# A change to a kernel

A Trainium2 kernel in raw Bass. Each change is traced through the code before it is run; then its result is given, and at the end why.

## The inputs

From the reference program:

~~~python
D_MODEL = 1024
BATCH = 1
SEQ = 512
DEPTH = 2
N_ATTN_HEADS = 8
HEAD_DIM = 64
ATTN_WIDTH = N_ATTN_HEADS * HEAD_DIM
LRU_WIDTH = D_MODEL // 2
LRU_BLOCKS = 8
LRU_BLOCK = LRU_WIDTH // LRU_BLOCKS
LRU_CONV = 4
LRU_C = 8.0
CONV_WIDTH = D_MODEL // 2
CONV_KERNEL = 31
MOBA_BLOCK = 256
MOBA_TOPK = 3
MOBA_QCHUNK = 64
IDX_HEADS = 8
IDX_DIM = 64
DSA_TOPK_MAX = 256
DSA_QCHUNK = 128
REL_BUCKETS = 32
REL_MAX_EXACT = REL_BUCKETS // 2
REL_MAX_DIST = 128
D_FF = 2816
EPS = 1e-6
NEG = -1e30
EVEN_SPLITS = (LRU_WIDTH, LRU_WIDTH, ATTN_WIDTH, ATTN_WIDTH, ATTN_WIDTH)
ODD_SPLITS = (2 * CONV_WIDTH, ATTN_WIDTH, ATTN_WIDTH, ATTN_WIDTH, IDX_HEADS * IDX_DIM, IDX_DIM, IDX_HEADS)
kernel_name = 'hybrid_rglru_moba_conformer_dsa_macaron'
~~~

The reference program's inputs, by name, type and shape:

~~~text
x: float32 [1, 512, 1024]
rel_bias: float32 [32, 8]
ffn1_norm: float32 [2, 1024]
ffn1_w_gate: float32 [2, 1024, 2816]
ffn1_w_up: float32 [2, 1024, 2816]
ffn1_w_down: float32 [2, 2816, 1024]
mix_norm: float32 [2, 1024]
ffn2_norm: float32 [2, 1024]
ffn2_w_gate: float32 [2, 1024, 2816]
ffn2_w_up: float32 [2, 1024, 2816]
ffn2_w_down: float32 [2, 2816, 1024]
ev_w_in: float32 [1, 1024, 2560]
ev_conv_w: float32 [1, 4, 512]
ev_conv_b: float32 [1, 512]
ev_ra_w: float32 [1, 8, 64, 64]
ev_ra_b: float32 [1, 512]
ev_ix_w: float32 [1, 8, 64, 64]
ev_ix_b: float32 [1, 512]
ev_lambda: float32 [1, 512]
ev_q_norm: float32 [1, 64]
ev_k_norm: float32 [1, 64]
ev_w_out: float32 [1, 1024, 1024]
od_w_in: float32 [1, 1024, 3144]
od_dw_w: float32 [1, 31, 512]
od_dw_b: float32 [1, 512]
od_ln_g: float32 [1, 512]
od_ln_b: float32 [1, 512]
od_q_norm: float32 [1, 64]
od_k_norm: float32 [1, 64]
od_w_out: float32 [1, 1024, 1024]
~~~

## The kernel

This version passes the check below. Parts that the changes do not touch are left out, as marked.

~~~python
from contextlib import ExitStack
import numpy as np
import concourse.bass as bass
from concourse import mybir
F32 = mybir.dt.float32
F32R = mybir.dt.float32r
ALU = mybir.AluOpType
ACT = mybir.ActivationFunctionType
AX_X = mybir.AxisListType.X
ds = bass.ds
P = 128
T = 512
TT = T // P
D = 1024
# ... lines 15 to 29 left out
LRU_C = 8.0
# ... lines 31 to 56 left out
EVEN_UNITS = 4 * EVEN_IN + OUT_UNITS
ODD_FIRST = IDX_IN + GLU_IN + CONV_UNITS[0]
ODD_BASE = [ODD_FIRST + sum(ODD_IN[:i]) for i in range(5)]
ODD_UNITS = ODD_BASE[4] + OUT_UNITS
PHASES = ("ffn", "even", "ffn", "ffn", "odd", "ffn")
PHASE_UNITS = {"ffn": FFN_UNITS, "even": EVEN_UNITS, "odd": ODD_UNITS}
UNIT_BASE = [sum(PHASE_UNITS[p] for p in PHASES[:i]) for i in range(len(PHASES) + 1)]
NUNITS = UNIT_BASE[-1]
ODD_START = UNIT_BASE[PHASES.index("odd")]
ODD_END = ODD_START + ODD_UNITS
ODD_RAW = 3
ODD_SLOT = (1, 2, 0)
def in_odd(n):
    return type(n) is int and ODD_START <= n < ODD_END
def odd_before(slot):
    return sum(m % RAW == slot for m in range(ODD_START, ODD_END))
X_UPDATES = {"ffn": len(GROUPS) * KT, "even": 0, "odd": 0}
X_BASE = [sum(X_UPDATES[p] for p in PHASES[:i]) for i in range(len(PHASES) + 1)]
LATE_BASE = [sum(SPLIT_TILES - 1 for p in PHASES[:i] if p in LATE) for i in range(len(PHASES) + 1)]
FFN_BASE = [FT * PHASES[:i].count("ffn") for i in range(len(PHASES) + 1)]
VEC_SIZES = (("norm", len(PHASES) * KT), ("conv_w", 4 * TAPS), ("conv_b", 4), ("ra_b", 4), ("ix_b", 4),
             ("lam", 4), ("ev_q", 1), ("ev_k", 1), ("dw_w", 4 * DW_TAPS), ("dw_b", 4), ("ln_g", 4),
             ("ln_b", 4), ("od_q", 1), ("od_k", 1))
COL = {}
NVEC = 0
for _name, _n in VEC_SIZES:
    COL[_name] = NVEC
    NVEC += _n
def build(nc, xt_in, w_stream, vec_in, bd_in, relb_in, onehot_in, ident_in, out):
    with ExitStack() as ctx:
        top = [(nc.sbuf_base + 31) // 32 * 32]
        def sb(name, shape, dt=F32, at=None):
            size = int(np.prod(shape[1:])) * 4
            if at is None:
                at, top[0] = top[0], top[0] + (size + 31) // 32 * 32
            return nc.alloc_sbuf_tensor_at(name, shape, dt, offset=at)
        def sem(name):
            return ctx.enter_context(nc.semaphore(name))
        xt = sb("xt", [P, KT * T])
        xs_hi = sb("xs_hi", [P, KT, T], F32R)
        xs_lo = sb("xs_lo", [P, KT, T], F32R)
        raw = sb("raw", [P, RAW, UNIT])
        w_lo_3rd = sb("w_lo_3rd", [P, UNIT], F32R, at=top[0] - 4 * UNIT)
        w_hi = sb("w_hi", [P, 2, UNIT], F32R)
        w_lo = sb("w_lo", [P, 2, UNIT], F32R)
        a_hi = sb("a_hi", [P, 8 * T], F32R)
        gelu_1_at = top[0] + 7 * T * 4
        a_lo = sb("a_lo", [P, 8 * T], F32R)
        vec = sb("vec", [P, NVEC])
        ident = sb("ident", [P, P])
        ones = sb("ones", [P, P])
        small = sb("small", [P, 8])
        rcol = sb("rcol", [P, TT])
        rstd = sb("rstd", [P, T])
        half = sb("half", [P, T])
        t0 = sb("t0", [P, T])
        t1 = sb("t1", [P, T])
        t2 = sb("t2", [P, T])
        sqb = sb("sqb", [P, 2, T])
        acc = sb("acc", [P, T])
# ... lines 117 to 122 stand in the diff
        q_hi = sb("q_hi", [P, 2, T], F32R)
        q_lo = sb("q_lo", [P, 2, T], F32R)
        k_hi = sb("k_hi", [P, 2, T], F32R)
        k_lo = sb("k_lo", [P, 2, T], F32R)
        v_hi = sb("v_hi", [P, 2, TT, 3 * HD], F32R)
        v_lo = sb("v_lo", [P, 2, TT, 3 * HD], F32R)
        hstd = sb("hstd", [P, 16])
        hinv = sb("hinv", [P, 2, 16])
        probs = sb("probs", [P, 2, T])
        negmax = sb("negmax", [P, 4])
        rowsum = sb("rowsum", [P, 4])
        rowinv = sb("rowinv", [P, 4])
        pt_hi = sb("pt_hi", [P, 14, P], F32R)
        pt_lo = sb("pt_lo", [P, 14, P], F32R)
        shared = top[0]
        bdr_hi = sb("bdr_hi", [P, 2, 4, P], F32R)
        bdr_lo = sb("bdr_lo", [P, 2, 4, P], F32R)
        xc_hi = sb("xc_hi", [P, T], F32R)
        xc_lo = sb("xc_lo", [P, T], F32R)
        xr_pad = sb("xr_pad", [P, T + TAPS])[:, :]
        xc = sb("xc", [P, T])[:, :]
        gelu = [sb("gelu_0", [P, T])[:, :], sb("gelu_1", [P, T], at=gelu_1_at)[:, :]]
        ra = sb("ra", [P, T])[:, :]
        ri = sb("ri", [P, T])[:, :]
        hh = sb("hh", [P, T])[:, :]
        even_more = [acc[:, :], sb("row_3", [P, T])[:, :]]
        even_top = top[0]
        top[0] = shared
        causal = sb("causal", [P, P])[:, :]
        isc = sb("isc", [P, P * (2 + 3 + 4)])[:, :]
        top8 = sb("top8", [P, 8])[:, :]
        wi = sb("wi", [P, TT * HEADS])[:, :]
        relu = [probs[:, 0, :], probs[:, 1, :]]
        c_pad = [sb(f"c_pad{j}", [P, T + DW_TAPS - 1])[:, :] for j in range(4)]
        cv = [sb(f"cv{j}", [P, T])[:, :] for j in range(4)]
        probs_more = sb("probs_more", [P, 2, T], at=top[0])
        ki_hi = sb("ki_hi", [P, T], F32R)
        ki_lo = sb("ki_lo", [P, T], F32R)
        branch_sum = c_pad[0][:, 0:T]
        branch_inv = c_pad[1][:, 0:T]
        branch_diag = c_pad[2][:, 0:T]
        squares = [c[:, 0:T] for c in c_pad]
        odd_top = top[0]
        top[0] = shared + 2 * 4 * UNIT
        table = sb("table", [HEADS, SKEW])[:, :]
        relb = sb("relb", [BUCKETS, HEADS])[:, :]
        onehot = sb("onehot", [BUCKETS, T])[:, :]
        bd_raw = sb("bd_raw", [P, UNIT])[:, :]
        assert max(even_top, odd_top, top[0]) <= nc.sbuf_usable_end, (even_top, odd_top)
        skew = nc.dram_tensor("skew", [HEADS, P, SKEW], F32).ap()
        ps_s = ctx.enter_context(nc.psum_tensor("ps_s", [P, 2, T], F32))
        ps_t = ctx.enter_context(nc.psum_tensor("ps_t", [P, 2, T], F32))
        ps_unit = ctx.enter_context(nc.psum_tensor("ps_unit", [P, 2, T], F32))
        ps_misc = ctx.enter_context(nc.psum_tensor("ps_misc", [P, T], F32))
        ps_y = ctx.enter_context(nc.psum_tensor("ps_y", [P, T], F32))
        w_landed = [sem(f"w_landed{s}") for s in range(RAW)]
        w_hi_done = sem("w_hi_done")
        w_lo_done = sem("w_lo_done")
        odd_landed = [sem(f"odd_landed{s}") for s in range(ODD_RAW)]
        minus_hi_done = sem("minus_hi_done")
# ... lines 183 to 243 left out
        sig_r_done = sem("sig_r_done")
        sig_i_done = sem("sig_i_done")
        tanh_done = sem("tanh_done")
        decay_done = sem("decay_done")
        sqa_done = sem("sqa_done")
        ix_done = sem("ix_done")
        mult2_done = sem("mult2_done")
        mult_done = sem("mult_done")
# ... lines 252 to 256 left out
        sp_done = sem("sp_done")
        sp_inv_done = sem("sp_inv_done")
        spe_done = sem("spe_done")
# ... lines 260 to 327 left out
        def gate_bank(j, which):
            return ps_misc[:, :] if (j, which) == (3, 1) else ps_y[:, :]
# ... lines 330 to 335 left out
        def gain(col, d):
            return vec[:, ds(COL[col] + d, 1)]
# ... lines 338 to 343 left out
                sp.dma_start(xt_tile(d), xt_in[d]).then_inc(x_landed[d], 16)
                if d == 3:
                    load(1, 1)
            for n in range(2, RAW):
                load(n, n)
            sp.dma_start(ident[:, :], ident_in).then_inc(c_landed, 16)
            sp.dma_start(relb, relb_in).then_inc(c_landed, 16)
            sp.dma_start(onehot, onehot_in).then_inc(c_landed, 16)
            sp.dma_start(bd_raw, bd_in).then_inc(c_landed, 16)
            def odd_used(n):
                k = n - ODD_START
                sp.wait_ge(w_hi_done, n + 1)
                sp.wait_ge(lo_landed[k % ODD_RAW], 16 * (k // ODD_RAW + 1))
            def odd_load(n):
                k, slot = n - ODD_START, ODD_SLOT[(n - ODD_START) % ODD_RAW]
                if k < ODD_RAW:
                    sp.wait_ge(w_lo_done, max(m for m in range(ODD_START) if m % RAW == slot) + 1)
                else:
                    odd_used(n - ODD_RAW)
                sp.dma_start(raw[:, slot, :], w_stream[n]).then_inc(odd_landed[k % ODD_RAW], 16)
            with sp.Fori(1, ODD_START // RAW) as i:
                for s in range(RAW):
                    sp.wait_ge(w_lo_done, i * RAW + (s - RAW + 1))
                    load(i * RAW + s, s)
            for n in range(ODD_START // RAW * RAW, ODD_START):
                sp.wait_ge(w_lo_done, n - RAW + 1)
                load(n, n % RAW)
            for n in range(ODD_START, ODD_END):
                odd_load(n)
            for n in range(ODD_END, ODD_END + RAW):
                users = [m for m in range(ODD_START, ODD_END) if ODD_SLOT[(m - ODD_START) % ODD_RAW] == n % RAW]
                if users:
                    odd_used(users[-1])
                else:
                    sp.wait_ge(unit_done, max(m for m in range(ODD_START, ODD_END) if (m - ODD_START) % ODD_RAW == 0) + 1)
                load(n, n % RAW)
            after = -(-(ODD_END + RAW) // RAW)
            for n in range(ODD_END + RAW, after * RAW):
                sp.wait_ge(w_lo_done, n - RAW + 1 - ODD_UNITS)
                load(n, n % RAW)
            with sp.Fori(after, NUNITS // RAW) as i:
                for s in range(RAW):
                    sp.wait_ge(w_lo_done, i * RAW + (s - RAW + 1 - ODD_UNITS))
                    load(i * RAW + s, s)
            for n in range(NUNITS // RAW * RAW, NUNITS):
                sp.wait_ge(w_lo_done, n - RAW + 1 - ODD_UNITS)
                load(n, n % RAW)
            for d in range(KT):
                sp.wait_ge(x_added, X_BASE[-1] - KT + d + 1)
                sp.dma_start(out[d], xt_tile(d)).then_inc(stored, 16)
            sp.wait_ge(stored, 16 * KT)
        @block.gpsimd
        def _(pool):
            def constant(n, out, value):
                nc.gpsimd.memset(out, value).then_inc(const_done, 1)
                pool.wait_ge(const_done, n)
            sp_count = [0]
            def sp_step(ins):
                sp_count[0] += 1
                ins.then_inc(sp_done, 1)
# ... lines 404 to 409 stand in the diff
                pool.wait_ge(sp_inv_done, 1)
                sp_step(nc.gpsimd.tensor_tensor(z, z, e, ALU.mult))
                sp_step(nc.gpsimd.tensor_tensor(z2, z, z, ALU.mult))
                sp_step(nc.gpsimd.tensor_scalar(p, z2, 1.0 / 17, 1.0 / 15, ALU.mult, ALU.add))
                for c in (13, 11, 9, 7, 5, 3, 1):
                    sp_step(nc.gpsimd.tensor_tensor(p, p, z2, ALU.mult))
                    sp_step(nc.gpsimd.tensor_scalar(p, p, 1.0 / c, None, ALU.add))
                sp_step(nc.gpsimd.tensor_tensor(p, p, z, ALU.mult))
# ... lines 418 to 425 stand in the diff
            constant(4, head_sel[:, :], 0.0)
            for h in range(2):
                constant(5 + h, head_sel[h * HD:(h + 1) * HD, h:h + 1], 1.0)
            for b, buf in enumerate((v_hi, v_lo)):
                for par in range(2):
                    constant(7 + 2 * b + par, buf[:, par, :, HD:2 * HD].bitcast(F32), 0.0)
            pool.wait_ge(vec_landed, 16)
            for c, name in enumerate(("ev_q", "od_q")):
                nc.gpsimd.tensor_scalar(gq8[:, c:c + 1], gain(name, 0), HD ** -0.5, None, ALU.mult).then_inc(gq_done, 1)
            pool.wait_ge(gq_done, 2)
            softplus()
            pool.wait_ge(bd_hi_done, 1)
            nc.gpsimd.tensor_tensor(bdr_lo[:, :, :, :].rearrange("p a b c -> p (a b c)"), bd_raw,
                                    bdr_hi[:, :, :, :].rearrange("p a b c -> p (a b c)").bitcast(F32), ALU.subtract).then_inc(bd_lo_done, 1)
            def add_raw(n):
                k = n - ODD_START
                pool.wait_ge(minus_hi_done, k + 1)
                pool.dma_start(odd_lo(n), raw[:, ODD_SLOT[k % ODD_RAW], :], accum_op=ALU.add).then_inc(lo_landed[k % ODD_RAW], 16)
            if "odd" in PHASES:
                for n in range(ODD_START, ODD_START + 3):
                    add_raw(n)
                pool.wait_ge(unit_done, UNIT_BASE[PHASES.index("odd")])
                pool.wait_ge(unit_read, UNIT_BASE[PHASES.index("odd")])
                nc.gpsimd.memset(causal, 0.0).then_inc(causal_done, 1)
                pool.wait_ge(causal_done, 1)
                nc.gpsimd.affine_select(out=causal, in_=causal, compare_op=ALU.is_ge, fill=NEG, base=0,
                                        pattern=[[-1, P]], channel_multiplier=1).then_inc(causal_done, 1)
                for n in range(ODD_START + 3, ODD_END):
                    add_raw(n)
        @block.tensor
        def _(pe):
            def product(ps, lhs_hi, lhs_lo, rhs_hi, rhs_lo, first, last):
                pe.matmul(ps, lhs_hi, rhs_hi, start=first, stop=False)
                pe.matmul(ps, lhs_hi, rhs_lo, start=False, stop=False)
                return pe.matmul(ps, lhs_lo, rhs_hi, start=False, stop=last)
            lo_of_unit = [None]
            after_odd = [0]
            def start_unit(n, is_first=False):
                if in_odd(n):
                    k = n - ODD_START
                    pe.wait_ge(w_hi_done, n + 1)
                    pe.wait_ge(lo_landed[k % ODD_RAW], 16 * (k // ODD_RAW + 1))
                    lo_of_unit[0] = odd_lo(n)
                else:
                    pe.wait_ge(w_lo_done, n + (1 - after_odd[0]))
                    lo_of_unit[0] = None
                if not is_first:
                    pe.wait_ge(unit_read, n - 1)
            def blocks(s, ks, rhs_hi, rhs_lo, nk=KT, wait=None):
                lo = w_lo[:, s, :] if lo_of_unit[0] is None else lo_of_unit[0]
                for k in ks:
                    if wait:
                        wait(k)
                    w = slice(k * P, (k + 1) * P)
                    mm = product(ps_unit[:, s, :], w_hi[:, s, w], lo[:, w], rhs_hi(k), rhs_lo(k),
                                 k == 0, k == nk - 1)
                return mm
            def of_x(hi):
                return (lambda k: xs_hi[:, k, :]) if hi else (lambda k: xs_lo[:, k, :])
            def of_a(hi):
# ... lines 486 to 571 left out
            def weigh(a, half):
                pe.wait_ge(pt_lo_done, 8 * a + 4 * half + 4)
                if half == 0 and a < 4:
                    pe.wait_ge(sig_i_done, a + 1)
                elif half == 0:
                    pe.wait_ge(y_lo_done, a)
                for h in range(2):
                    for j in range(2 * half + 2):
                        w = slice(h * HD, h * HD + P)
                        at = turned_at(h, 2 * half) + j
                        if j < 2 * half + 1:
                            step = turned_at(h, 2 * half + 1) - turned_at(h, 2 * half)
                            b, t = slice(at, at + step + 1, step), 2 * half
                        else:
                            b, t = slice(turned_at(h, j) + j, turned_at(h, j) + j + 1), j
                        mm = product(ps_y[:, t * P:(2 * half + 2) * P], v_hi[:, a % 2, j, w], v_lo[:, a % 2, j, w],
                                     pt_hi[:, b, :], pt_lo[:, b, :], h == 0 and j == 0, h == 1 and j == 2 * half + 1)
# ... lines 589 to 601 left out
            def lru_gate(j, which):
                if which == 0:
# ... lines 604 to 607 left out
                elif j < 3:
                    pe.wait_ge(sig_r_done, j + 1)
                else:
                    pe.wait_ge(kn_done, 4)
                product(gate_bank(j, which), bdr_hi[:, which, j, :], bdr_lo[:, which, j, :], xc_hi[:, :], xc_lo[:, :],
                        True, True).then_inc(gate_r_done if which == 0 else gate_i_done, 1)
# ... lines 614 to 790 left out
        def _(act):
            def minus_hi(n):
# ... lines 793 to 795 left out
                act.activation(odd_lo(n), raw[:, ODD_SLOT[k % ODD_RAW], :], ACT.Copy, scale=-1.0).then_inc(minus_hi_done, 1)
# ... lines 797 to 818 left out
            def split_x(i, d):
                act.activation(xs_hi[:, d, :], xt_tile(d), ACT.Copy, scale=gain("norm", i * KT + d)).then_inc(x_hi_done, 1)
# ... lines 821 to 823 left out
            def norm_std(i):
                act.wait_ge(ssq_done, i + 1)
                act.activation(small[:, 1:1 + TT], ps_misc[:, 0:TT], ACT.Sqrt, bias=small[:, 0:1],
                               scale=1.0 / D).then_inc(std_done, 1)
# ... lines 828 to 868 left out
            def q_high(a):
                if a >= 2:
                    act.wait_ge(score_done, 8 * (a - 1))
                act.activation(q_hi[:, a % 2, :], t0[:, :], ACT.Copy, scale=gq8[:, a // 4:a // 4 + 1]).then_inc(q_hi_done, 1)
            def head_std(a):
                act.wait_ge(hssq_done, a + 1)
                if a:
                    act.wait_ge(hinv_done, a)
                act.activation(hstd[:, :], ps_misc[:, 0:16], ACT.Sqrt, bias=small[:, 0:1], scale=1.0 / HD).then_inc(hstd_done, 1)
            def v_high(a):
                act.wait_ge(vt_done, a + 1)
                if a >= 2:
                    act.wait_ge(pv_done, 2 * (a - 1))
                v = ps_misc[:, :].rearrange("p (t f) -> p t f", f=P)
                for h in range(2):
                    ins = act.activation(v_hi[:, a % 2, :, 2 * h * HD:2 * h * HD + HD], v[:, :, h * HD:(h + 1) * HD], ACT.Copy)
                ins.then_inc(v_hi_done, 1)
            def k_high(a):
                act.wait_ge(kn_done, a + 1)
                if a >= 2:
                    act.wait_ge(score_done, 8 * (a - 1))
                act.activation(k_hi[:, a % 2, :], t1[:, :], ACT.Copy).then_inc(k_hi_done, 1)
            def scale_scores(a, r):
                R, c, n = 8 * a + r, r, (r // 2 + 1) * P
                if on_dve(a, r):
                    return
                act.wait_ge(score_done, R + 1)
                act.wait_ge(hinv_done, a + 1)
                if R >= 4:
                    act.wait_ge(turned_done, R - 3)
                act.activation(row_of(a, R)[:, 0:n], ps_s[:, R % 2, 0:n], ACT.Copy,
                               scale=hinv[:, a % 2, c:c + 1]).then_inc(scaled_q_done, 1)
            def exp(a, r):
                R, n = 8 * a + r, (r // 2 + 1) * P
                act.wait_ge(biased_done, R + 1)
                p = row_of(a, R)[:, 0:n]
                act.activation(p, p, ACT.Exp, scale=-1.0, bias=negmax[:, R % 4:R % 4 + 1], accum_out=rowsum[:, R % 4:R % 4 + 1]).then_inc(exp_done, 1)
            def pt_high(a, r):
                R, n = 8 * a + r, r // 2 + 1
                at = turned_at(r % 2, r // 2)
                act.wait_ge(turned_done, R + 1)
                act.activation(pt_hi[:, at:at + n, :],
                               ps_t[:, R % 2, 0:n * P].rearrange("p (j t) -> p j t", t=P), ACT.Copy).then_inc(pt_hi_done, 1)
            def y_high(a):
                act.wait_ge(pv_done, 2 * (a + 1))
                act.activation(a_hi[:, (4 + a % 4) * T:(5 + a % 4) * T], ps_y[:, :], ACT.Copy).then_inc(y_hi_done, 1)
            def attend(a, p, first):
                if p == 0 and not first:
                    y_high(a - 1)
                if p < 4:
                    scale_scores(a, 2 * p)
                    scale_scores(a, 2 * p + 1)
                for r in (2 * p - 2, 2 * p - 1):
                    if r >= 0:
                        pt_high(a, r)
                if p < 4:
                    exp(a, 2 * p)
                    exp(a, 2 * p + 1)
            def pair_in(a, u, n):
                if u == 0:
                    square_q(a, n, 0)
                    q_high(a)
                if u == 1:
                    square_q(a, n, 1)
                if u == 2 and a == 7:
                    head_std(a)
                if u == 3:
# ... lines 936 to 945 stand in the diff
                loads[0] += 1
# ... lines 947 to 960 stand in the diff
            def lru_high(j):
                act.wait_ge(ly_done, j + 1)
                act.activation(a_hi[:, j * T:(j + 1) * T], hh, ACT.Copy).then_inc(l_hi_done, 1)
            def lru(j, u):
                if 0 <= j < 3:
                    if u == 1:
                        lru_decay(j)
                    if u == 2:
                        lru_root(j)
                    if u == 3:
                        gate_gelu(j)
                        load_table(ACT.Exp)
                    if u == (4 if j == 2 else 3):
                        lru_high(j)
                if j < 2 and u == 4:
                    conv_high_part(j + 1)
            def conv_high_part(j):
                act.wait_ge(conv_done, 4 * (j + 1))
                act.activation(xc_hi[:, :], xc, ACT.Copy).then_inc(xc_hi_done, 1)
            def last_lru(u):
# ... lines 981 to 989 stand in the diff
                    lru_root(3)
            def prepare(step):
                if step == 0:
                    act.activation(bdr_hi[:, :, :, :].rearrange("p a b c -> p (a b c)"), bd_raw, ACT.Copy).then_inc(bd_hi_done, 1)
                    act.wait_ge(table_mm, 1)
                    act.activation(table[:, 0:T], ps_y[0:HEADS, :], ACT.Copy).then_inc(table_done, 1)
                    act.wait_ge(table_done, 1)
                    act.dma_start(skew, table.rearrange("h (o y) -> h o y", o=1).to_broadcast([HEADS, P, SKEW])).then_inc(skewed, 16)
                if step == 1:
                    act.wait_ge(skewed, 16)
                    act.dma_start(bias_t[:, :, :], skew.rearrange("h p y -> h (p y)")[:, P - 1:P - 1 + P * (SKEW - 1)].rearrange(
                        "h (p y) -> p h y", y=SKEW - 1)[:, :, 0:T]).then_inc(bias_landed, 16)
            def mix_out(i, a):
                n = out_base(i)
                for u in range(5):
                    attend(a, u, False)
                    if PHASES[i] == "even" and u in (0, 2, 3):
                        last_lru(u)
                    if PHASES[i] == "even" and u == 4:
                        gate_gelu(3)
                    if u < SPLIT_TILES - (PHASES[i] == "even"):
                        m = n + u + 2
                        split_hi(m, m % RAW, m % 2)
                    if PHASES[i] == "even" and u == 1:
                        last_lru(u)
                if PHASES[i] == "even":
                    m = late_unit(i)
                    split_hi(m, m % RAW, m % 2)
                    lru_high(3)
                y_high(a)
                for d in range(KT):
                    m = n + 3 + d
                    if d == 0:
                        split_hi(n + 6, (n + 6) % RAW, (n + 6) % 2)
                    if d == KT - 1:
                        split_hi(m, m % RAW, m % 2)
                    act.wait_ge(*late(i, d, late_read, unit_read))
                    split_x(i + 1, d)
                    if d == 0:
                        split_hi(n + 7, (n + 7) % RAW, (n + 7) % 2)
                    if d == 3 or d == 5:
                        m = n + 8 + (d - 3) // 2
                        split_hi(m, m % RAW, m % 2)
            def even(i):
                n0 = UNIT_BASE[i]
                for it in range(4):
# ... lines 1036 to 1048 stand in the diff
                            attend(it - 1, u, it == 1)
                        pair_in(it, u, n)
                        lru(it - 1, u)
                mix_out(i, 3)
            def index_row(q):
                n = (2 + q // HEADS) * P
                act.wait_ge(idx_done, q + 1)
                if q >= 2:
                    act.wait_ge(isc_done, q - 1)
                act.activation(relu[q % 2][:, 0:n], ps_s[:, q % 2, 0:n], ACT.Relu).then_inc(relu_done, 1)
            def odd(i):
                n0 = UNIT_BASE[i]
                for m in range(GLU_FIRST):
                    n = n0 + m
                    split_hi(n + 2, (n + 2) % RAW, (n + 2) % 2)
                    if m == 0:
                        norm_std(i)
                glu_gate(1, n0 + 1)
                for u in range(IDX_IN):
                    n = n0 + GLU_FIRST + u
                    split_hi(n + 2, (n + 2) % RAW, (n + 2) % 2)
                    if u == 0:
                        conv_high(0)
                        act.wait_ge(unit_read, n + 1)
                        act.activation(ki_hi[0:HD, :], t0[0:HD, :], ACT.Copy).then_inc(ki_hi_done, 1)
                        act.wait_ge(ki_lo_done, 1)
                        act.dma_start(ki_hi[HD:P, :].bitcast(F32), ki_hi[0:HD, :].bitcast(F32)).then_inc(ki_landed, 16)
                        act.dma_start(ki_lo[HD:P, :].bitcast(F32), ki_lo[0:HD, :].bitcast(F32)).then_inc(ki_landed, 16)
                    else:
                        act.wait_ge(unit_read, n + 1)
                        act.activation(a_hi[:, (3 + u) * T:(4 + u) * T], t1[:, :], ACT.Copy).then_inc(qi_hi_done, 1)
                for m in range(GLU_FIRST, GLU_IN):
                    n = n0 + IDX_IN + m
                    for q in range(FIRST_ROW[m], FIRST_ROW[m] + sum(ROWS_AFTER[m])):
                        index_row(q)
                    split_hi(n + 2, (n + 2) % RAW, (n + 2) % 2)
                    if m % 2:
                        glu_gate(m, n)
                    if m == 4:
                        conv_high(1)
                for n in range(n0 + IDX_IN + GLU_IN, n0 + ODD_FIRST):
                    split_hi(n + 2, (n + 2) % RAW, (n + 2) % 2)
                for it in range(4):
                    for u in range(ODD_SLOTS[it]):
                        n = n0 + ODD_BASE[it] + u
                        if it == 3 and u == 1:
                            conv_norm(u)
                        if u == 3 and it < 3:
                            head_std(4 + it)
                            load_table(ACT.Exp)
                        if u < ODD_IN[it]:
                            split_hi(n + 2, (n + 2) % RAW, (n + 2) % 2)
                        if u == 1 and it in (1, 2):
                            conv_high(it + 1)
                        if it:
                            attend(4 + it - 1, u, it == 1)
                        if it == 3 and u == 4:
                            load_table(ACT.Silu)
                        if it == 3 and u == 4:
                            conv_silu(0)
                        pair_in(4 + it, pair_step(it, u), n)
                        if it == 3 and u > 1:
                            conv_norm(u)
                        if u == 2 and it == 3:
                            load_table(ACT.Exp)
                mix_out(i, 7)
            def glu_gate(m, n):
                act.wait_ge(unit_read, n + 1)
                act.activation(t2[:, :], t2[:, :], ACT.Sigmoid).then_inc(glu_sig_done, 1)
# ... lines 1118 to 1123 left out
            def conv_norm(u):
# ... lines 1125 to 1128 left out
                if u == 2:
                    act.wait_ge(var_mm, 1)
                    act.activation(small[:, 1:1 + TT], ps_y[:, 0:TT], ACT.Sqrt, bias=small[:, 0:1], scale=1.0 / (4 * P)).then_inc(ln_std_done, 1)
# ... lines 1132 to 1140 left out
            def conv_silu(c):
                act.wait_ge(scaled_done, c + 1)
                act.activation(cv[c], cv[c], ACT.Silu, bias=gain("ln_b", c)).then_inc(cy_done, 1)
            act.dma_start(vec[:, :], vec_in).then_inc(vec_landed, 16)
# ... lines 1145 to 1151 left out
            act.activation(sp[:, 0:4], vec[:, COL["lam"]:COL["lam"] + 4], ACT.Abs).then_inc(spe_done, 1)
            act.wait_ge(spe_done, 1)
            act.activation(sp[:, 4:8], sp[:, 0:4], ACT.Exp, scale=-1.0).then_inc(spe_done, 1)
# ... lines 1155 to 1159 left out
        def _(dve):
# ... lines 1161 to 1168 left out
            def split_x(i, d):
                dve.wait_ge(x_hi_done, i * KT + d + 1)
                dve.scalar_tensor_tensor(xs_lo[:, d, :], xt_tile(d), gain("norm", i * KT + d),
# ... lines 1172 to 1177 left out
                else:
                    dve.wait_ge(acc_done, i * KT + d)
                    dve.tensor_tensor(acc[:, :], acc[:, :], sqb[:, d % 2, :], ALU.add).then_inc(acc_done, 1)
# ... lines 1181 to 1192 left out
            def norm_rstd(i):
# ... lines 1194 to 1196 left out
                dve.tensor_scalar(half[:, :], rstd[:, :], 0.5, None, ALU.mult).then_inc(half_done, 1)
# ... lines 1198 to 1225 left out
            def add_down(n, s, d, x_count):
# ... lines 1227 to 1229 left out
                dve.tensor_tensor(t0[:, :], ps_unit[:, s, :], half[:, :], ALU.mult).then_inc(unit_read, 1)
                dve.wait_ge(unit_read, n + 1)
                dve.tensor_tensor(xt_tile(d), xt_tile(d), t0[:, :], ALU.add).then_inc(x_added, 1)
# ... lines 1233 to 1285 left out
            def k_normed(a):
                dve.wait_ge(kbc_done, a + 1)
                dve.scalar_tensor_tensor(t1[:, :], t1[:, :], gain("ev_k" if a < 4 else "od_k", 0), ps_misc[:, :],
# ... lines 1289 to 1292 left out
            def v_low(a):
                dve.wait_ge(v_hi_done, a + 1)
                v = ps_misc[:, :].rearrange("p (t f) -> p t f", f=P)
                for h in range(2):
                    w = slice(2 * h * HD, 2 * h * HD + HD)
                    ins = dve.tensor_tensor(v_lo[:, a % 2, :, w], v[:, :, h * HD:(h + 1) * HD],
                                            v_hi[:, a % 2, :, w].bitcast(F32), ALU.subtract)
                ins.then_inc(v_lo_done, 1)
            def row_bias(a, r):
# ... lines 1302 to 1304 left out
                if on_dve(a, r):
# ... lines 1306 to 1308 left out
                    dve.scalar_tensor_tensor(p, ps_s[:, R % 2, 0:n], hinv[:, a % 2, c:c + 1], keep(t), ALU.mult,
                                             ALU.add).then_inc(masked_done, 1)
# ... lines 1311 to 1315 left out
                dve.tensor_tensor_reduce(p, p, bias_t[:, 2 * (a % 4) + h, T - n:T], -1.0, 3e38, ALU.add, ALU.min,
# ... lines 1317 to 1335 left out
                dve.tensor_tensor(a_lo[:, w], ps_y[:, :], a_hi[:, w].bitcast(F32), ALU.subtract).then_inc(y_lo_done, 1)
            def attend(a, p, first):
                if p == 0 and not first:
                    y_low(a - 1)
                if p < 4:
                    row_bias(a, 2 * p)
                    row_bias(a, 2 * p + 1)
                for r in (2 * p - 2, 2 * p - 1):
                    if r >= 0:
                        pt_low(a, r)
            def attend_end(a, p):
                if p < 4:
                    row_norm(a, 2 * p)
                    row_norm(a, 2 * p + 1)
            def pair_read(a, u, n):
                if u < 3:
                    (q_scaled, k_scaled, v_scaled)[u](a, n)
            def pair_in(a, u):
                if u == 0:
                    q_low(a)
                if u == 2 and a == 7:
                    head_inv(a)
                if u == 3:
                    v_low(a)
                if u == 4:
                    if 0 < a < 3:
                        lru_low(a - 1)
                    k_normed(a)
                    if a == 3:
                        lru_gated(2)
                    k_low(a)
                    if a == 3:
                        lru_low(2)
            def lru_in(j, n):
                dve.wait_ge(unit_done, n + 1)
                dve.wait_ge(pad_done, 1)
                if j:
                    dve.wait_ge(conv_done, 4 * j)
                dve.tensor_tensor(xr_pad[:, TAPS - 1:TAPS - 1 + T], ps_unit[:, n % 2, :], rstd[:, :], ALU.mult).then_inc(unit_read, 1)
            def lru_conv(j, n):
                dve.wait_ge(unit_read, n + 1)
                if j:
                    dve.wait_ge(ix_done, j)
                for k in range(TAPS):
                    src, w = xr_pad[:, k:k + T], gain("conv_w", TAPS * j + k)
                    if k == 0:
                        dve.tensor_scalar(xc, src, w, gain("conv_b", j), ALU.mult, ALU.add).then_inc(conv_done, 1)
                    else:
                        dve.scalar_tensor_tensor(xc, src, w, xc, ALU.mult, ALU.add).then_inc(conv_done, 1)
                    dve.wait_ge(conv_done, 4 * j + k + 1)
            def gate_in(j, n):
                dve.wait_ge(unit_done, n + 1)
                if j >= 2:
                    dve.wait_ge(ly_done, j - 1)
                dve.tensor_tensor(gelu[j % 2], ps_unit[:, n % 2, :], rstd[:, :], ALU.mult).then_inc(unit_read, 1)
            def lru_low(j):
                dve.wait_ge(l_hi_done, j + 1)
                dve.tensor_tensor(a_lo[:, j * T:(j + 1) * T], hh, a_hi[:, j * T:(j + 1) * T].bitcast(F32), ALU.subtract).then_inc(l_lo_done, 1)
            def lru_mult(j):
                dve.wait_ge(sqa_done, j + 1)
# ... lines 1396 to 1402 stand in the diff
                dve.tensor_tensor(ri, ri, half[:, :], ALU.mult).then_inc(u_done, 1)
                dve.wait_ge(u_done, j + 1)
                dve.wait_ge(mult2_done, j + 1)
                dve.tensor_tensor_scan(hh, ra, ri, 0.0, ALU.mult, ALU.add).then_inc(scan_done, 1)
            def lru_gated(j):
                dve.wait_ge(scan_done, j + 1)
                dve.wait_ge(gelu_done, j + 1)
                dve.tensor_tensor(hh, hh, gelu[j % 2], ALU.mult).then_inc(ly_done, 1)
            def conv_rest(j):
                dve.wait_ge(xc_hi_done, j + 1)
                dve.tensor_tensor(xc_lo[:, :], xc, xc_hi[:, :].bitcast(F32), ALU.subtract).then_inc(xc_lo_done, 1)
            def lru(j, u, n):
                if 0 <= j:
                    if u == 1:
                        lru_mult(j)
                    if u == 2:
                        lru_input(j)
                    if u == 3:
                        lru_scan(j)
                        if j < 2:
                            lru_gated(j)
                if u == 3 and j < 2:
                    lru_conv(j + 1, n)
                if u == 4 and j < 2:
                    conv_rest(j + 1)
            def last_lru(u, n):
                if u == 0:
                    lru_conv(3, n - 2)
                    conv_rest(3)
                if u == 2:
                    lru_input(3)
                    lru_mult(3)
            def mix_out(i, a):
                n = out_base(i)
                for u in range(5):
                    if PHASES[i] == "odd" and u == 0:
                        conv_norm(5)
                    attend(a, u, False)
                    if PHASES[i] == "even" and u == 0:
                        gate_in(3, n - 1)
                        split_lo(n + 1, (n + 1) % RAW, (n + 1) % 2)
                    attend_end(a, u)
                    if PHASES[i] == "even" and u < 3:
                        last_lru(u, n)
                    if u < SPLIT_TILES:
                        dve.wait_ge(unit_done, n + u + 1)
                        dve.tensor_tensor(xt_tile(u), xt_tile(u), ps_unit[:, (n + u) % 2, :], ALU.add).then_inc(unit_read, 1)
                        m = n + u + 2
                        if PHASES[i] == "odd" or u < SPLIT_TILES - 1:
                            split_lo(m, m % RAW, m % 2)
                    if PHASES[i] == "even" and u == 3:
                        lru_scan(3)
                if PHASES[i] == "even":
                    lru_gated(3)
                    lru_low(3)
                    m = late_unit(i)
                    split_lo(m, m % RAW, m % 2)
                y_low(a)
                dve.wait_ge(unit_read, n + SPLIT_TILES)
                if PHASES[i] == "even":
# ... lines 1463 to 1474 left out
            def add_late(i, d):
                dve.wait_ge(*late(i, d, late_done, unit_done))
                dve.tensor_tensor(xt_tile(d), xt_tile(d), late_bank(i, d), ALU.add).then_inc(late(i, d, late_read, unit_read)[0], 1)
# ... lines 1478 to 1510 left out
            def index_row(q):
# ... lines 1512 to 1517 left out
                else:
                    dve.wait_ge(isc_done, q)
                    dve.scalar_tensor_tensor(keep(t), r, w, keep(t), ALU.mult, ALU.add).then_inc(isc_done, 1)
            def cut_round(c):
                t, r = 1 + c // 16, c % 16
                if r == 0:
# ... lines 1524 to 1526 left out
                    dve.tensor_tensor(diag_part, diag_part, causal, ALU.add).then_inc(sel_done, 1)
# ... lines 1528 to 1538 left out
            def tap():
# ... lines 1540 to 1542 left out
                src, w = c_pad[j][:, k:k + T], gain("dw_w", DW_TAPS * j + k)
                if k == TE_TAPS[j]:
                    dve.wait_ge(glu_done, j + 1)
                    dve.tensor_scalar(cv[j], src, w, gain("dw_b", j), ALU.mult, ALU.add).then_inc(dw_done, 1)
                else:
                    dve.wait_ge(dw_done, c)
                    dve.scalar_tensor_tensor(cv[j], src, w, cv[j], ALU.mult, ALU.add).then_inc(dw_done, 1)
# ... lines 1550 to 1564 left out
            def conv_add(j, c, n):
                dve.wait_ge(unit_done, n + 1)
                dve.wait_ge(dw_done, taps[0])
                dve.tensor_tensor(cv[j], cv[j], ps_unit[:, n % 2, :], ALU.add).then_inc(unit_read, 1)
                dve.wait_ge(unit_read, n + 1)
            def conv_norm(u):
# ... lines 1571 to 1573 left out
                if u == 0:
                    dve.wait_ge(dw_done, sum(VE_TAPS))
                    step(1, dve.tensor_tensor(branch_sum, cv[0], cv[1], ALU.add))
                    step(2, dve.tensor_tensor(branch_sum, branch_sum, cv[2], ALU.add))
                    dve.tensor_tensor(branch_sum, branch_sum, cv[3], ALU.add).then_inc(ln_add_done, 1)
                if u == 1:
                    dve.wait_ge(mean_mm, 1)
                    for c in range(4):
                        dve.scalar_tensor_tensor(cv[c], ps_misc[:, :], -1.0 / (4 * P), cv[c], ALU.mult, ALU.add).then_inc(cen_done, 1)
                if u == 2:
                    dve.wait_ge(cen_sq_done, 4)
                    step(3, dve.tensor_tensor(branch_sum, squares[0], squares[1], ALU.add))
                    step(4, dve.tensor_tensor(branch_sum, branch_sum, squares[2], ALU.add))
                    dve.tensor_tensor(branch_sum, branch_sum, squares[3], ALU.add).then_inc(ln_add_done, 1)
# ... lines 1588 to 1600 left out
            def conv_scaled(c):
                dve.scalar_tensor_tensor(cv[c], cv[c], gain("ln_g", c), branch_inv, ALU.mult, ALU.mult).then_inc(scaled_done, 1)
# ... lines 1603 to 1780 left out
def lay_out(a):
# ... lines 1782 to 1808 left out
    vec = np.concatenate(
# ... lines 1810 to 1823 left out
    return {
        "xt_in": a["x"][0].T.reshape(KT, P, T),
        "w_stream": w_stream,
        "vec_in": vec,
# ... lines 1828 to 1842 left out
~~~

## The check

Each version is built for the chip and then run in the instruction-level simulator with its race detector on. The run must end, and the outputs must be finite and agree with the reference within bounds. A version can fail by a data race, a semaphore race, a deadlock, NaN or inf, wrong values, a read of memory that it has not written, or a refusal by the build. The simulator fills memory that was never written with NaN and refuses most reads of bytes that still belong to an earlier tile. The race detector takes semaphore waits and drains, with what follows from them, as order. Queue order serves between TensorE's matmuls and transposes, except in the row-tile case below; on another engine it does not order a compute instruction's write after an earlier compute instruction's read, whatever the distance. It also counts as data races, when nothing orders them, two engines on one PSUM bank and 32-partition quadrant, reads included; two matmuls from different row tiles of one tiling mode into one bank and quadrant; and two Pool instructions in which different Q7 cores both read or both write the same 16 partitions, the cores being counted from each operand's start partition. A wait on an engine's compute instruction covers its earlier compute instructions. Most reads of SBUF or PSUM bytes last written under another tensor's name are refused, padding included.

## Change 1, to the kernel above

~~~diff
--- before.py
+++ after.py
@@ -117,6 +117,7 @@
         diag = sb("diag", [P, T])
         bias_t = sb("bias_t", [P, HEADS, T])
         c8 = sb("c8", [P, 8])[:, :]
+        gate_b = sb("gate_b", [P, 8])
         sp = sb("sp", [P, 16])[:, :]
         gq8 = sb("gq8", [P, 2])
         head_sel = sb("head_sel", [P, 2])
@@ -404,6 +405,7 @@
                 pool.wait_ge(sp_done, sp_count[0])
             def softplus():
                 lam = vec[:, COL["lam"]:COL["lam"] + 4]
+                sp_step(nc.gpsimd.tensor_scalar(gate_b[:, :], vec[:, COL["ra_b"]:COL["ra_b"] + 8], 0.5, None, ALU.mult))
                 e, z, z2, p = sp[:, 4:8], sp[:, 8:12], sp[:, 12:16], sp[:, 0:4]
                 pool.wait_ge(spe_done, 2)
                 sp_step(nc.gpsimd.tensor_scalar(z2, e, 2.0, None, ALU.add))
@@ -418,8 +420,8 @@
                 sp_step(nc.gpsimd.tensor_scalar(z2, lam, -1.0, 0.0, ALU.mult, ALU.max))
                 sp_step(nc.gpsimd.tensor_scalar(p, p, 2.0, None, ALU.mult))
                 sp_step(nc.gpsimd.tensor_tensor(p, p, z2, ALU.add))
-                sp_step(nc.gpsimd.tensor_scalar(c8[:, 0:4], p, LRU_C, None, ALU.mult))
-                sp_step(nc.gpsimd.tensor_scalar(c8[:, 4:8], p, -LRU_C, None, ALU.mult))
+                sp_step(nc.gpsimd.tensor_scalar(c8[:, 0:4], p, 0.5 * LRU_C, None, ALU.mult))
+                sp_step(nc.gpsimd.tensor_scalar(c8[:, 4:8], p, -0.5 * LRU_C, None, ALU.mult))
             constant(1, ones[:, :], 1.0)
             constant(2, small[:, 0:1], EPS)
             constant(3, table[:, T:SKEW], NEG)
@@ -936,10 +938,10 @@
                     v_high(a)
                 if u == 4:
                     k_high(a)
-            def gate_sigmoid(j, which):
+            def gate_tanh(j, which):
                 act.wait_ge((gate_r_done, gate_i_done)[which], j + 1)
-                act.activation((ra, ri)[which], gate_bank(j, which), ACT.Sigmoid,
-                               bias=gain(("ra_b", "ix_b")[which], j)).then_inc((sig_r_done, sig_i_done)[which], 1)
+                act.activation((ra, ri)[which], gate_bank(j, which), ACT.Tanh, scale=0.5,
+                               bias=gate_b[:, 4 * which + j:4 * which + j + 1]).then_inc((sig_r_done, sig_i_done)[which], 1)
             loads = [0]
             def load_table(function):
                 act.activation(small[:, 7:8], small[:, 0:1], function).then_inc(table_loaded, 1)
@@ -947,14 +949,14 @@
                 act.wait_ge(table_loaded, loads[0])
             def lru_decay(j):
                 act.wait_ge(sig_r_done, j + 1)
-                act.activation(half[:, :], ra, ACT.Tanh, scale=c8[:, j:j + 1]).then_inc(tanh_done, 1)
+                act.activation(half[:, :], ra, ACT.Tanh, scale=c8[:, j:j + 1], bias=c8[:, j:j + 1]).then_inc(tanh_done, 1)
                 act.wait_ge(tanh_done, j + 1)
-                act.activation(ra, ra, ACT.Exp, scale=c8[:, 4 + j:5 + j]).then_inc(decay_done, 1)
+                act.activation(ra, ra, ACT.Exp, scale=c8[:, 4 + j:5 + j], bias=c8[:, 4 + j:5 + j]).then_inc(decay_done, 1)
                 act.wait_ge(decay_done, j + 1)
                 act.activation(hh, ra, ACT.Square).then_inc(sqa_done, 1)
             def lru_root(j):
                 act.wait_ge(mult2_done, j + 1)
-                act.activation(half[:, :], half[:, :], ACT.Sqrt).then_inc(mult_done, 1)
+                act.activation(half[:, :], half[:, :], ACT.Sqrt, scale=0.25).then_inc(mult_done, 1)
             def gate_gelu(j):
                 g = gelu[j % 2]
                 act.activation(g, g, ACT.Gelu_apprx_tanh).then_inc(gelu_done, 1)
@@ -981,9 +983,8 @@
                 if u == 0:
                     conv_high_part(3)
                 if u == 1:
-                    gate_sigmoid(3, 0)
-                    gate_sigmoid(3, 1)
-                    load_table(ACT.Exp)
+                    gate_tanh(3, 0)
+                    gate_tanh(3, 1)
                 if u == 2:
                     lru_decay(3)
                 if u == 3:
@@ -1036,13 +1037,13 @@
                     for u in range(5):
                         n = n0 + 5 * it + u
                         if it and u == 1:
-                            gate_sigmoid(it - 1, 0)
+                            gate_tanh(it - 1, 0)
                         if u == 3:
                             head_std(it)
                             load_table(ACT.Exp)
                         split_hi(n + 2, (n + 2) % RAW, (n + 2) % 2)
                         if it and u == 1:
-                            gate_sigmoid(it - 1, 1)
+                            gate_tanh(it - 1, 1)
                         if it == 0 and u == 0:
                             norm_std(i)
                         if it:
@@ -1396,7 +1397,7 @@
                 dve.scalar_tensor_tensor(half[:, :], hh, 1.0, half[:, :], ALU.add, ALU.mult).then_inc(mult2_done, 1)
             def lru_input(j):
                 dve.wait_ge(sig_i_done, j + 1)
-                dve.tensor_tensor(ri, ri, xc, ALU.mult).then_inc(ix_done, 1)
+                dve.scalar_tensor_tensor(ri, ri, 1.0, xc, ALU.add, ALU.mult).then_inc(ix_done, 1)
             def lru_scan(j):
                 dve.wait_ge(mult_done, j + 1)
                 dve.wait_ge(ix_done, j + 1)
~~~

### Trace

1. The diff, in order.
 - Allocation: `gate_b`, [P, 8] fp32, 32 bytes per partition, placed before `sp`.
 - `softplus` start: a new first `sp_step` on Pool writes `gate_b` from `vec` at `COL["ra_b"]`, 8 columns, times 0.5. It increments `sp_done`.
 - `softplus` end: both halves of `c8` are scaled by 0.5.
 - `gate_sigmoid` becomes `gate_tanh`: Tanh, scale 0.5, bias from `gate_b`, same banks and semaphores.
 - `lru_decay`: bias added to the Tanh and the Exp, from `c8`.
 - `lru_root`: scale 0.25.
 - `last_lru`: calls renamed, one `load_table(ACT.Exp)` dropped.
 - `even`: calls renamed.
 - `lru_input`: `ri * xc` becomes `(ri + 1) * xc` on VectorE.

2. Algebra of the gates. sigmoid(z) = (1 + tanh(z/2)) / 2. With z = g + b, `scale=0.5` and bias 0.5*b give tanh(z/2) = t, since an ACTIVATE applies scale and bias before the function. The recurrence gate needs c * r = 0.5c * (t + 1) = 0.5c * t + 0.5c, and `scale=c8[...], bias=c8[...]` gives exactly that, for both the Tanh and the negative Exp. For the input gate, (t + 1) * xc is twice i * xc. Sqrt(0.25 * m) is half of sqrt(m), and `ri * half` in `lru_scan` multiplies the two, so 2 * 0.5 = 1. The values agree.

3. Indices. `VEC_SIZES` puts `("ra_b", 4), ("ix_b", 4)` side by side, so `COL["ra_b"]` to +8 covers both. For which = 0, j = 0 the column is 0; which = 0, j = 2 gives 2; which = 1, j = 3 gives 7, the last of 8. Every bias is a [P, 1] SBUF pointer, legal on ScalarE. The `c8` columns stay j and 4 + j. The allocation grows by 32 bytes, and its total cannot be formed from the printed lines.

4. Is `gate_b` written before ScalarE reads it? `gate_tanh` waits only on `gate_r_done` or `gate_i_done`. The gate product uses `bdr_lo`, which Pool writes after `softplus()`, and each `sp_step` ends in `pool.wait_ge(sp_done, sp_count[0])`. `bd_lo_done` therefore follows every softplus step. The TensorE wait on it is not printed, but the product cannot read `bdr_lo` safely without one, direct or through another engine's wait. Under that wait both `gate_b` and `c8` are ordered before the first gate activation. The source `vec` is covered by `pool.wait_ge(vec_landed, 16)` before the call.

5. Dropped `load_table`. `loads[0]` is counted at trace time, increasing with each call, and the helper's own wait uses that count, so one call fewer leaves those waits matched. The dropped block wrote no buffer except `small[:, 7:8]`. Tanh and Exp share a set by the Trainium skill's page on ScalarE activation LUTs, which fits the removal.

6. `lru_input` operands: `ri` and `xc` are SBUF, start partition 0, immediate 1.0. The increment stays `ix_done`, one per call, and the output is in place as before. In `lru_root`, `half` keeps its wait on `mult2_done`. Nothing changes in order here.

7. The count of `sp_done`. Old sequence on Pool: wait `spe_done` 2; write `z2 = e + 2`, `sp_done` = 1; wait `sp_inv_done` 1; then `tensor_tensor(z, z, e, ALU.mult)`, `sp_done` = 2. New sequence: write `gate_b`, `sp_done` = 1; wait `spe_done` 2; write `z2`, `sp_done` = 2; wait `sp_inv_done` 1; then `z * e`, `sp_done` = 3. Does any other engine depend on the absolute value?

8. Before `z * e`, something must have put a value into `z`, that is `sp[:, 8:12]`. The printed Pool lines write no `z` earlier, and the ScalarE lines write only `sp[:, 0:4]` and `sp[:, 4:8]`. The name `sp_inv_done` and the series in z*z with z = e / (e + 2) show that another engine takes the reciprocal of `z2` into `z` and increments `sp_inv_done`. That line is left out, and the diff does not touch it.

9. What can its wait be? The only signal attached to the `z2` write is `sp_done`. In the passing code that write makes it 1, and Pool then stops at `sp_inv_done`, so `sp_done` cannot reach 2 before the reciprocal. A wait of 2 would have hung the passing code, and no wait on it would have raced. The unchanged wait is therefore for `sp_done` >= 1.

10. Run with the new code. `vec` lands and Pool completes `gate_b`, so `sp_done` = 1. The reciprocal's wait is met. Pool is still at `pool.wait_ge(spe_done, 2)`, for ScalarE's Abs and Exp, and has not written `sp[:, 12:16]`. Could `spe_done` on the reciprocal's engine order it? That would order `e`, not Pool's later write of `z2`. Could `sp_inv_done` order it? It comes after the reciprocal and holds back only step 3 and what follows it on Pool. The read of `z2` and Pool's write of `z2` have nothing between them.

11. Consequence beside the race. On a schedule where the reciprocal goes first it reads bytes never written, NaN in the simulator. The same missing order is the cause. A later wait for the final softplus count, if one exists unprinted, would fall one step short, but step 4 covers its data through `bd_lo_done`.

12. Weighing. The algebra, columns and operands hold. The inserted `sp_step` shifts every value of `sp_done` by one, while the reciprocal's wait, fixed at 1 by step 9, now vouches for `gate_b` rather than `z2`. This missing order exists on every schedule; the unwritten read depends on timing. The expected report is a data race on `sp[:, 12:16]` between Pool's write and the reciprocal's read, with an uninitialised read or NaN as the less likely first report.

Verdict before the run: it fails with a data race (chance of passing: 5 in 100).

### Result

The version failed with a data race.

~~~text
RaceCondition: Single-core race (core 0)
READ(sp_74) without proper synchronization with prior op WRITE(sp_74) which is Pool instruction #19, but this READ is only synchronized with Pool instructions through #18.
Prior Instruction I-417 :  PL TensorScalarPtr wait:S[spe_done]>=2 out=[dt.float32@sp_74_set+12:[[16, 128], [1, 4]]] in=[dt.float32@sp_74_set+4:[[16, 128], [1, 4]], 2] op0=AluOpType.add reverse0=False op1=AluOpType.bypass reverse1=False apply_transpose=False is_tensor_scalar_addr=False is_scalar_tensor_tensor=False is_tensor_tensor_scan=False negate_second_output=False  update:S[sp_done]++1
Current Instruction I-9794 : DVE Reciprocal wait:S[sp_done]>=1 out=[dt.float32@sp_74_set+8:[[16, 128], [1, 4]]] in=[dt.float32@sp_74_set+12:[[16, 128], [1, 4]]]  update:S[sp_inv_done]++1
~~~

## Trying a fix

Step 10 found it. I-417 is Pool's instruction #19, writing `z2` (`sp_74_set+12`); I-9794 is the VectorE Reciprocal, whose `wait:S[sp_done]>=1` reaches only #18, the inserted `gate_b` step. The repair can give count 1 back to `z2`; appending `gate_b` keeps all 24 old counts.

~~~diff
--- before.py
+++ after.py
@@ -406,5 +406,4 @@
             def softplus():
                 lam = vec[:, COL["lam"]:COL["lam"] + 4]
-                sp_step(nc.gpsimd.tensor_scalar(gate_b[:, :], vec[:, COL["ra_b"]:COL["ra_b"] + 8], 0.5, None, ALU.mult))
                 e, z, z2, p = sp[:, 4:8], sp[:, 8:12], sp[:, 12:16], sp[:, 0:4]
                 pool.wait_ge(spe_done, 2)
@@ -423,4 +422,5 @@
                 sp_step(nc.gpsimd.tensor_scalar(c8[:, 0:4], p, 0.5 * LRU_C, None, ALU.mult))
                 sp_step(nc.gpsimd.tensor_scalar(c8[:, 4:8], p, -0.5 * LRU_C, None, ALU.mult))
+                sp_step(nc.gpsimd.tensor_scalar(gate_b[:, :], vec[:, COL["ra_b"]:COL["ra_b"] + 8], 0.5, None, ALU.mult))
             constant(1, ones[:, :], 1.0)
             constant(2, small[:, 0:1], EPS)
~~~

Count 1 again means `z2`, and count 24 again means all of `c8`. Count 25 completes `gate_b` before Pool issues `bdr_lo`, so the gate products likely order it before `gate_tanh`. The extra increment follows all earlier ones, so it is safe for any wait on them. Space is unchanged. What remains is a hidden fault, such as an order that the dropped `load_table` supplied; its neighbouring wait on `sig_r_done` makes that unlikely. Chance of passing: 88 in 100.

The patched version passed the check.

The run confirms that the restored counts and the late `gate_b` write leave no report in the simulator; the patched version was not run on a chip. The patch cures the fault, takes nothing out of the change and adds no wait beyond what the change had. The forecast guessed at TensorE's left-out wait for `bdr_lo`. The Reciprocal's wait on `sp_done` is printed only in the message; the code lines shown hold no other engine's wait on it, and whether the left-out lines hold more cannot be seen.

## Why change 1 failed

The rule comes from the message and the check: a semaphore wait orders only what its value covers. Before the change, `z2` was the first write to increment `sp_done`, and Pool's stop at `sp_inv_done` kept the count at 1 until the reciprocal had finished.

A chip could be harmed. The engines run unsynchronized except through semaphores, by the Trainium skill's architecture page, so the Reciprocal can read stale bytes of `sp[:, 12:16]` and spoil `c8`. How often that would happen was not run.

The trace in hindsight. Steps 7 to 10 decided it, and their counts hold.

Steps 8 and 9 inferred an unprinted instruction, and the message shows it as they described it, on VectorE. Step 9's argument from a hang at 2 holds.

Step 4 rested on an unprinted TensorE wait for `bd_lo_done`. The patched version relies on the same protection, with `gate_b` written later still but before Pool writes `bdr_lo`. The unwritten read or NaN of step 11 was not what the run reported first. It shares the same cause, and the patched version passed without it.

To carry over. When an instruction that increments a counting semaphore is inserted ahead of existing ones, recount which instruction each fixed wait value on another engine now covers. Here a helper with its own trace-time counter adjusted only Pool's waits.
